# A change to a kernel

A Trainium2 kernel in Tile. Each change is traced through the code before it is run; then its result is given, and at the end why.

## The inputs

From the reference program:

~~~python
D_MODEL = 1024
BATCH = 1
SEQ = 512
DEPTH = 1
N_META = 16
CHUNK = 128
PAD = CHUNK - N_META
RET_HEADS = 4
RET_DK = D_MODEL // RET_HEADS
RET_DV = 2 * RET_DK
SB_HEADS = D_MODEL // 64
SB_DH = 64
D_FF = -(-8 * D_MODEL // (3 * 256)) * 256
ROPE_BASE = 10000.0
NORM_EPS = 1e-6
GN_EPS = 1e-5
PROJ_SPLIT = (
    RET_HEADS * RET_DK,
    RET_HEADS * RET_DK,
    RET_HEADS * RET_DV,
    RET_HEADS * RET_DV,
    SB_HEADS * SB_DH,
    SB_HEADS * SB_DH,
    SB_HEADS * SB_DH,
    D_MODEL,
    D_MODEL,
)
PROJ_WIDTH = sum(PROJ_SPLIT)
kernel_name = "hybrid_retention_stickbreaking_block"
_drawn_inputs = setup_inputs
def setup_inputs(seed: int = 0) -> dict:
    key = jax.random.key(seed)
    ks = jax.random.split(key, 12)
    f32 = jnp.float32
    nrm = lambda k, shape, fan: jax.random.normal(k, shape, f32) * (fan ** -0.5)
    gain = lambda k: 1.0 + 0.02 * jax.random.normal(k, (DEPTH, D_MODEL), f32)
    return {
        "x": jax.random.normal(ks[0], (BATCH, SEQ, D_MODEL), f32),
        "meta_tokens": jax.random.normal(ks[1], (N_META, D_MODEL), f32),
        "w_in": nrm(ks[2], (DEPTH, D_MODEL, PROJ_WIDTH), D_MODEL),
        "w_ret_out": nrm(ks[3], (DEPTH, RET_HEADS * RET_DV, D_MODEL), RET_HEADS * RET_DV),
        "w_sb_out": nrm(ks[4], (DEPTH, SB_HEADS * SB_DH, D_MODEL), SB_HEADS * SB_DH),
        "w_out": nrm(ks[5], (DEPTH, D_MODEL, D_MODEL), D_MODEL),
        "w_ffn_in": nrm(ks[6], (DEPTH, D_MODEL, 2 * D_FF), D_MODEL),
        "w_ffn_out": nrm(ks[7], (DEPTH, D_FF, D_MODEL), D_FF),
        "norm_mix_pre": gain(ks[8]),
        "norm_mix_post": gain(ks[9]),
        "norm_ffn_pre": gain(ks[10]),
        "norm_ffn_post": gain(ks[11]),
    }
def setup_inputs(seed=0):
    import zlib
    import numpy as np
    out = dict(_drawn_inputs(seed))
    spreads = {}
    factors = {'norm_mix_post': 3.466, 'norm_ffn_pre': 3.518, 'norm_ffn_post': 4.904}
    for name, (base, spread) in spreads.items():
        noise = np.random.default_rng([zlib.crc32(name.encode()), seed]).standard_normal(out[name].shape)
        drawn = base * np.exp(spread * noise) if base else spread * noise
        out[name] = __import__('jax').numpy.asarray(drawn.astype(out[name].dtype))
    for name, factor in factors.items():
        out[name] = (out[name] * factor).astype(out[name].dtype)
    return out
~~~

## The kernel

This version passes the check below. Parts that the changes do not touch are left out, as marked.

~~~python
from contextlib import ExitStack
import numpy as np
import concourse.bass as bass
import concourse.tile as tile
from concourse import mybir
from concourse.masks import make_identity
from concourse._compat import with_exitstack
F32 = mybir.dt.float32
F32R = mybir.dt.float32r
AF = mybir.ActivationFunctionType
ALU = mybir.AluOpType
PSUM = bass.MemoryType.PSUM
P = 128
NM = 16
T = 512
L = NM + T
NT = T // P
D = 1024
KD = D // P
RH, DK, DV = 4, 256, 512
# ... lines 21 to 23 left out
O_RQ, O_RK, O_RV, O_RG = 0, 1024, 2048, 4096
O_SQ, O_SK, O_SV, O_GA, O_GB = 6144, 7168, 8192, 9216, 10240
LS = "left"
RS = "right"
# ... lines 28 to 46 left out
):
# ... lines 48 to 54 left out
    ps_a = ps_ac.enter_context(tc.tile_pool(name="ps_a", bufs=2, space=PSUM))
    def bank_p():
        return ps_p.tile([P, 512], F32, tag="p", name="pp")
    def bank_a():
        return ps_a.tile([P, 2, 512], F32, tag="a", name="pa")
# ... lines 60 to 62 left out
    wraw = ctx.enter_context(tc.tile_pool(name="wraw", bufs=2, side=LS, reuse_waits="tile"))
    wun = ctx.enter_context(tc.tile_pool(name="wun", bufs=5, side=LS, reuse_waits="tile"))
# ... lines 65 to 75 left out
    def lo_of(lo, src, hi):
        nc.vector.tensor_tensor(lo, src, hi.bitcast(F32), op=ALU.subtract)
    def split(hi, lo, src):
        nc.scalar.activation(hi, src, AF.Copy)
        lo_of(lo, src, hi)
    def load_units(src, kn, cn, views, wun=wun):
        raw = wraw.tile([P, kn, cn], F32, tag="raw", name="raw")
        nc.sync.dma_start(raw, src.rearrange("(k p) c -> p k c", p=P))
        res = []
        for ks, kl, cs, cl in views:
            wh = wun.tile([P, kl, cl], F32R, tag="wh", name="wh")
            wl = wun.tile([P, kl, cl], F32R, tag="wl", name="wl")
            split(wh, wl, raw[:, ks : ks + kl, cs : cs + cl])
# ... lines 89 to 93 left out
    def feat_mm(dst, unit, xh, xl, kn=KD):
        wh, wl = unit
# ... lines 96 to 99 left out
    def tok_mm(dst, units, xh, xl, first=True, last=True, k0=0):
        n = sum(u[0].shape[1] for u in units)
        i = 0
        for wh, wl in units:
            for kk in range(wh.shape[1]):
                k = k0 + i
                mm(dst, xh(k), wh[:, kk, :], start=(first and i == 0), stop=False)
                mm(dst, xh(k), wl[:, kk, :], start=False, stop=False)
                i += 1
                mm(dst, xl(k), wh[:, kk, :], start=False, stop=(last and i == n))
    def rstd_of(dst, ss, eps, scale, n=P):
        nc.vector.tensor_scalar(dst, ss, scale, eps, op0=ALU.mult, op1=ALU.add)
        nc.gpsimd.tensor_tensor(dst, dst, nhalf[:n], op=ALU.pow)
    H, KH = T // 2, KD // 2
    class Tokens:
        def __init__(self, xT, xL, off, h=H):
            self.xT, self.xL, self.off, self.h, self.sums = xT, xL, off, h, {}
        def quarter(self, i, j):
            k, t = slice(KH * i, KH * (i + 1)), slice(self.off + self.h * j, self.off + self.h * (j + 1))
            return self.xT[:, k, t], self.xL[:, k, t]
        def combine_rows(self, pool, temps):
            th = pool.tile([P, 4, KH, self.h], F32R, name="th", bufs=1)
            tl = pool.tile([P, 4, KH, self.h], F32R, name="tl", bufs=1)
# ... lines 123 to 143 stand in the diff
            t1, t2, t3, t4, u1, u3 = temps
            def differ(eng, dst, p, q, tmp):
                eng.tensor_tensor(dst, p[0], q[0], op=ALU.subtract)
                eng.tensor_tensor(tmp, p[1], q[1], op=ALU.subtract)
                eng.tensor_tensor(dst, dst, tmp, op=ALU.add)
            def less(eng, dst, p, t):
                eng.tensor_tensor(dst, p[0], t, op=ALU.subtract)
                eng.tensor_tensor(dst, dst, p[1], op=ALU.add)
            differ(nc.vector, t1, b12, b11, u1)
            differ(nc.gpsimd, t3, b22, b12, u3)
            less(nc.vector, t2, b22, t1)
            less(nc.vector, t4, b21, t2)
            for n, t in ((2, t2), (3, t3), (1, t1), (4, t4)):
                th = pool.tile([P, KH, H], F32R, name=f"th{n}", bufs=1)
                tl = pool.tile([P, KH, H], F32R, name=f"tl{n}", bufs=1)
                split(th, tl, t)
                self.sums[n] = (th, tl)
        def operand(self, name):
            h, l = self.quarter(int(name[1]) - 1, int(name[2]) - 1) if name[0] == "b" else self.sums[int(name[1])]
            return (lambda k: h[:, k, :]), (lambda k: l[:, k, :])
    PRODUCTS = [("a11", "b11"), ("a12", "b21"), ("s2", "t2"), ("s3", "t3"), ("s1", "t1"), ("s4", "b22"), ("a22", "t4")]
    def wun_split(v, low=None):
        wh = wun.tile([P, v.shape[1], v.shape[2]], F32R, tag="wh", name="wh")
        wl = wun.tile([P, v.shape[1], v.shape[2]], F32R, tag="wl", name="wl")
        nc.scalar.activation(wh, v, AF.Copy)
        (low or nc.vector).tensor_tensor(wl, v, wh.bitcast(F32), op=ALU.subtract)
        return wh, wl
    def feat_quarters(src, sums):
        raw = wraw.tile([P, KD, 2 * P], F32, tag="raw", name="raw")
# ... lines 173 to 178 left out
        nc.gpsimd.tensor_tensor(S1, A21, A22, op=ALU.add)
# ... lines 180 to 182 left out
        f, g = slice(0, KH), slice(KH, KD)
        a, b, c, d = wun_split(raw[:, :, 0:P]), wun_split(x), wun_split(y), wun_split(A22)
        cut = lambda u, k: (u[0][:, k, :], u[1][:, k, :])
        return dict(a11=cut(a, f), a12=cut(a, g), s2=cut(b, f), s3=cut(b, g), s1=cut(c, f), s4=cut(c, g), a22=d)
    def quarters_in_place(*srcs, low=None):
        raw = wraw.tile([P, KD, 2 * P], F32, tag="raw", name="raw")
# ... lines 189 to 194 left out
        nc.gpsimd.tensor_tensor(A22, A21, A22, op=ALU.add)
# ... lines 196 to 199 left out
        f, g = slice(0, KH), slice(KH, KD)
        at = lambda u, k: (u[0][:, k, :], u[1][:, k, :])
        return dict(a11=at(a, f), a12=at(a, g), s2=at(b, f), s4=at(b, g), s3=at(c, f), s1=at(c, g), a22=d)
    def tok_quarters(src, sums=None):
        raws = []
        for i in range(2):
            raw = wraw.tile([P, KH, 512], F32, tag="raw", name="raw")
# ... lines 207 to 213 left out
        if sums is None:
            u["a22"] = wun_split(A22)
            nc.gpsimd.tensor_tensor(A22, A21, A22, op=ALU.add)
# ... lines 217 to 219 left out
            u["s2"], u["s3"], u["s1"], u["s4"] = [wun_split(a) for a in (A11, A21, A22, A12)]
# ... lines 221 to 224 left out
        nc.gpsimd.tensor_tensor(A21, A21, A22, op=ALU.add)
        nc.gpsimd.tensor_tensor(x, A21, A11, op=ALU.subtract)
        nc.gpsimd.tensor_tensor(A12, A12, x, op=ALU.subtract)
        u["s2"], u["s3"], u["s1"] = wun_split(x), wun_split(y), wun_split(A21)
        u["s4"], u["a22"] = wun_split(A12), wun_split(A22)
        return u
    def seven(product, bank1, bank2, ub, after=lambda n: None):
# ... lines 232 to 234 left out
        nc.scalar.activation(ub[:, 1, :], p1, AF.Copy)
# ... lines 236 to 239 left out
        nc.vector.tensor_tensor(ub[:, 0:2, :], p, ub[:, 1:2, :].to_broadcast([P, 2, n]), op=ALU.add)
        p = bank1()
        product(3, p)
        nc.vector.tensor_tensor(ub[:, 2, :], p, ub[:, 1, :], op=ALU.add)
        p = bank1()
        product(4, p)
        nc.vector.tensor_tensor(ub[:, 1:4:2, :], p.rearrange("p (o n) -> p o n", o=1).to_broadcast([P, 2, n]), ub[:, 1:3, :], op=ALU.add)
# ... lines 247 to 250 left out
        nc.vector.tensor_tensor(ub[:, 1:3, :], p, ub[:, 1:3, :], op=ALU.add)
    def feat_seven(u, tok, ub):
# ... lines 253 to 255 left out
        one = iter([bank_p, bank_p, lambda: bank_a()[:, 0, :]])
        seven(product, lambda: next(one)()[:, :H], lambda: bank_b().rearrange("p (a b) -> p a b", a=2), ub)
    def tok_seven(u, tok, ub, **kw):
        def product(n, dst):
# ... lines 260 to 262 left out
            for s in range(2):
                ts_ = slice(s * P, (s + 1) * P)
                tok_mm(dst[:, s * 256 : (s + 1) * 256], [(wh, wl)], lambda k: xh(k)[:, ts_], lambda k: xl(k)[:, ts_])
        one = iter([bank_p, bank_p, bank_b])
        seven(product, lambda: next(one)(), bank_a, ub, **kw)
    hpool = ctx.enter_context(ExitStack())
    hn = hpool.enter_context(tc.tile_pool(name="hn", bufs=1, side=LS, reuse_waits="tile"))
    hT = hn.tile([P, KD, L], F32R, name="hT")
    hL = hn.tile([P, KD, L], F32R, name="hL")
    xm = hn.tile([P, KD, 48], F32R, name="xm")
    def xtok(k):
        return hT[:, k, NM:]
    def ltok(k):
        return hL[:, k, NM:]
# ... lines 277 to 279 left out
        for wh, wl in units:
# ... lines 281 to 286 left out
    mS_d = spill.tile([P, KD, T], F32, name="mS_d")
    gb_d = spill.tile([P, KD, T], F32, name="gb_d")
    ga_d = spill.tile([P, NGE, T], F32, name="ga_d")
    H2 = L // 2
    wide_c = ExitStack()
    wide_p = wide_c.enter_context(tc.tile_pool(name="wide", bufs=1, side=LS, reuse_waits="tile"))
    wide = Tokens(hT, hL, 0, H2)
    s2y = ExitStack()
    ypool = s2y.enter_context(tc.tile_pool(name="ypool", bufs=1, side=RS, reuse_waits="tile"))
    ysb = ypool.tile([P, KD, T], F32, name="ysb")
    class Work:
        def __init__(self):
            self.items, self.cur, self.units = [], None, {}
        def add(self, load, steps, due):
            self.items.append((load, steps, due))
        def step(self):
            while True:
                if self.cur is None:
                    if not self.items:
                        return 0
                    load, steps, self.due = self.items.pop(0)
                    if id(load) not in self.units:
                        self.units[id(load)] = load()
                    self.cur = steps(self.units.pop(id(load)))
# ... lines 311 to 319 left out
    def merge(main, work, cols):
        pieces = list(main)
        total = sum(w for w, _ in pieces)
        owed = 0.0
        for w, fn in pieces:
            fn()
            owed += cols * w / total
            while owed > 0:
                n = work.step()
# ... lines 329 to 331 left out
    def feat_steps(dst, unit, xh, xl, kn=KD):
        wh, wl = unit
        for k in range(kn):
            mm(dst, wh[:, k, :], xh(k), start=(k == 0), stop=False)
            mm(dst, wh[:, k, :], xl(k), start=False, stop=False)
            mm(dst, wl[:, k, :], xh(k), start=False, stop=(k == kn - 1))
            yield 3 * xh(k).shape[-1]
    def tok_steps(dst, units, xh, xl):
        n = sum(u[0].shape[1] for u in units)
        k = 0
        for wh, wl in units:
            for kk in range(wh.shape[1]):
# ... lines 344 to 347 left out
                yield 3 * wh.shape[-1]
    with tc.tile_pool(name="s2", bufs=2, side=RS, reuse_waits="tile") as s2:
        mask = s2.tile([P, L], F32, name="mask", bufs=1)
        nc.gpsimd.memset(mask, 0.0)
        nc.gpsimd.tensor_copy(mask[:, T - P + NM :], ident)
# ... lines 353 to 356 left out
        for i in range(NS):
            t = s2.tile([P, L + 2], F32, name=f"sm{i}", bufs=1)
            nc.gpsimd.memset(t[:, L : L + 2], 0.0)
            sms.append(t)
        for i in range(2):
            am = s2.tile([48, T], F32R, name=f"am{i}", bufs=1)
            nc.gpsimd.memset(am.bitcast(F32), 0.0)
            ams.append(am)
            vm = s2.tile([48, 4, P], F32R, name=f"vm{i}", bufs=1)
# ... lines 366 to 368 left out
        class Values:
            def __init__(self, c):
                self.c = c
            def load(self):
                c = self.c
                src = w_in[:, O_SV + 256 * c : O_SV + 256 * (c + 1)]
                self.vt = vts[c] = s2.tile([P, NT, 4, P], F32R, tag="vt", name="vt")
                self.units = load_units(src, KD, 256, [(0, 4, 0, 256), (4, 4, 0, 256)])
            def part(self, js):
                vt = self.vt
                for j in js:
                    ps = bank_p()[:, :256]
                    t0 = NM + j * P
                    yield from tok_steps(ps, self.units, lambda k: hT[:, k, t0 : t0 + P], lambda k: hL[:, k, t0 : t0 + P])
                    pv = ps.rearrange("p (h d) -> p h d", h=4)
                    split(vt[:, j, :, 0:DH], vt[:, j, :, DH:], pv)
            def tail(self, bank=bank_p):
                ps = bank()[:48, :256]
                k = 0
                for wh, wl in self.units:
                    for kk in range(4):
                        mm(ps, xm[:, k, :], wh[:, kk, :], start=(k == 0), stop=False)
                        mm(ps, xm[:, k, :], wl[:, kk, :], start=False, stop=(k == KD - 1))
                        k += 1
                        yield 2 * 256
                vs = s2.tile([NM, 256], F32, tag="vs", name="vs", bufs=1)
                nc.scalar.activation(vs, ps[32:48], AF.Copy)
                nc.vector.tensor_tensor(vs, ps[0:16], vs, op=ALU.add)
                vv = vs.rearrange("p (h d) -> p h d", h=4)
                vm = vms[self.c % 2]
                split(vm[0:16, :, 0:DH], vm[0:16, :, DH:], vv)
                nc.scalar.activation(vm[32:48, :, :], vm[0:16, :, :].bitcast(F32), AF.Copy)
            def whole(self):
                def steps(_):
                    yield from self.part(range(NT))
                    yield from self.tail()
# ... lines 405 to 471 stand in the diff
            qs, kd, kl = qks[p]
            q, kk = qs[hd], kd[hd]
            hs = slice(0, 64) if hd == 0 else slice(64, 128)
            n = NM + (i + 1) * P
            r0 = L - n
            ts_ = slice(i * P, (i + 1) * P)
            z = bank_a()
            if n > 512:
                for h in range(2):
                    cs = slice(264 * h, 264 * (h + 1))
                    mm(z[:, h, :264], q[:, ts_], kk[:, cs], start=True, stop=False)
                    mm(z[:, h, :264], q[hs, ts_], kl[hs, cs], start=False, stop=True)
                zv = z[:, :, :264]
                o3 = lambda t: t.rearrange("p (a b) -> p a b", a=2)
            else:
                zv = z[:, 0, :n]
                mm(zv, q[:, ts_], kk[:, :n], start=True, stop=False)
                mm(zv, q[hs, ts_], kl[hs, :n], start=False, stop=True)
# ... lines 490 to 492 left out
            nc.scalar.activation(o3(sm[:, r0:L]), zv, AF.Sigmoid, scale=-0.125)
            sp = s2.tile([P, n], F32, tag=f"sp{i}", name="sp", bufs=2)
            nc.scalar.activation(o3(sp), zv, AF.Sigmoid, scale=0.125)
            rev = sm[:, r0:L][:, ::-1]
            nc.vector.tensor_tensor_scan(rev, rev, mask[:, r0:][:, ::-1], 0.0, op0=ALU.mult, op1=ALU.max)
            nc.vector.tensor_tensor(sp, sp, sm[:, r0 + 1 : L + 1], op=ALU.mult)
            return sp
        def turn_meta(hd, att):
            am = ams[hd]
            pt = bank_b()
            for i in range(NT):
                turned(pt[:NM, i * P : (i + 1) * P], att[i][:, 0:NM], ident)
            nc.scalar.activation(am[0:16, :], pt[:NM, :], AF.Copy)
            lo_of(am[32:48, :], pt[:NM, :], am[0:16, :])
        def turn(j, att):
            w = T - j * P
            pt = bank_b()
            for i in range(j, NT):
                turned(pt[:, (i - j) * P : (i - j + 1) * P], att[i][:, NM + j * P : NM + (j + 1) * P], ident)
            ah = s2.tile([P, w], F32R, tag=f"ah{j}", name="ah", bufs=1 + (j > 1))
            al = s2.tile([P, w], F32R, tag=f"al{j}", name="al", bufs=1 + (j > 1))
            split(ah, al, pt[:, :w])
            return ah, al
        def values(p, hd, aT):
            hl = (2 * p + hd) % 4
            vt, vm, am = vts[p // 2], vms[(p // 2) % 2], ams[hd]
            y = bank_b()
            mm(y, vm[:, hl, :], am, start=True, stop=False)
            for n, j in enumerate((3, 2, 1, 0)):
                for t in range(2):
                    mm(y[:, j * P :], vt[:, j, hl, :], aT[j][t], start=False, stop=(n == NT - 1 and t == 1))
            a, b = (slice(0, 64), slice(64, 128)) if hd == 0 else (slice(64, 128), slice(0, 64))
            nc.scalar.activation(ysb[a, p, :], y[b], AF.Copy)
            nc.vector.tensor_tensor(ysb[a, p, :], y[a], ysb[a, p, :], op=ALU.add)
# ... lines 527 to 540 left out
                (1.0, z, 0, 3), (1.0, z, 0, 2), (0.8, z, 0, 1), (0.8, z, 0, 0),
                (1.0, z, 1, 3), (0.5, t, 0, 3), (0.5, t, 0, 2), (1.0, z, 1, 2), (1.0, t, 0, 1), (0.8, z, 1, 1),
                (1.2, tm, 0, 0), (1.2, t, 0, 0), (1.4, z, 1, 0), (0.8, pv, 0, 0),
                (0.5, t, 1, 3), (0.7, t, 1, 2), (1.0, t, 1, 1), (1.2, tm, 1, 0), (1.6, t, 1, 0), (0.5, pv, 1, 0),
            ]
            head = [(3.0, nop, 0, 0)] if p == 0 else []
            return [(w, lambda fn=fn, hd=hd, i=i: fn(hd, i)) for w, fn, hd, i in head + seq]
        NPAIR = SH // 2
        grow = s2.tile([KD, P], F32, name="grow", bufs=1)
        gcol = s2.tile([P, KD], F32, name="gcol", bufs=1)
        xts = [ysb[:, 2 * i : 2 * i + 2, :].rearrange("p a b -> p (a b)") for i in range(NT)]
        xts.append(xts[0])
        gps = bank_a()
        def xload(i):
            if i == NT:
                nc.sync.dma_start(xts[i][:NM], meta)
            else:
                nc.sync.dma_start(xts[i], x[i * P : (i + 1) * P, :])
        def innorm(i):
# ... lines 560 to 566 stand in the diff
            for j in range(2):
                hx = s2.tile([P, 512], F32, tag=("qa", "qb")[j], name="hx")
                cs = slice(512 * j, 512 * (j + 1))
                nc.vector.scalar_tensor_tensor(hx[:n], xt[:n, cs], ss[:n], gps[:n, j, :], op0=ALU.mult, op1=ALU.mult)
                pt = bank_b().rearrange("p (a b) -> p a b", a=4)
                for a in range(4):
                    turned(pt[:, a, :n], hx[:n, a * P : (a + 1) * P], ident[:n, :n])
                ks = slice(4 * j, 4 * j + 4)
                split(hT[:, ks, c0 : c0 + n], hL[:, ks, c0 : c0 + n], pt[:, :, :n])
        nc.sync.dma_start(grow, g_mix_pre.rearrange("o (k p) -> (o k) p", p=P))
        xload(0)
        pg = bank_b()
        turned(pg[:, :KD], grow, ident[:KD, :KD])
        nc.scalar.activation(gcol, pg[:, :KD], AF.Copy)
        for k in range(KD):
            turned(gps[:, k // 4, (k % 4) * P : (k % 4 + 1) * P], gcol[:, k : k + 1].to_broadcast([P, P]), ident)
        vals = [Values(0), Values(1)]
        innorm(0)
        vals[0].load()
        xload(1)
        vals[1].load()
        innorm(1)
        for i in range(2, NT + 1):
            xload(i)
        work = Work()
        qk_work(work, 0)
        for j in range(NT):
            for v in vals:
                for _ in v.part((j,)):
                    pass
            if j + 2 <= NT:
                innorm(j + 2)
        nc.vector.memset(xm[:, :, 16:32].bitcast(F32), 0.0)
# ... lines 600 to 606 stand in the diff
                pass
        work.settle(-1)
        pinned[0] = True
        QUEUE = ["q1", "b0", "q2", "b2", "q3", "v2", "q4", "b4", "q5", "v3", "q6", "b6", "q7", "a0", "a2"]
        COLS = [43000] * 8
        for i, e in enumerate(QUEUE):
            n = int(e[1])
            if e[0] == "q":
                qk_work(work, n)
            elif e[0] == "v":
                work.add(*Values(n).whole(), 2 * n - 1)
            else:
                gate_work(work, *((O_GB, n, gb_d) if e[0] == "b" else (O_GA, n, ga_d)), NPAIR)
        for p in range(NPAIR):
            merge(pair(p), work, COLS[p])
            work.settle(p)
        work.settle(NPAIR)
    pinned[0] = False
# ... lines 625 to 627 left out
    tokens = Tokens(hT, hL, NM)
    with tc.tile_pool(name="s3", bufs=2, side=RS, reuse_waits="tile") as s3:
        heads = Tokens(None, None, 0)
        q_of = lambda i, j: ysb[:, KH * i : KH * (i + 1), H * j : H * (j + 1)]
        own = {}
        for i, j in ((0, 0), (1, 0), (1, 1)):
            own[i, j] = [s3.tile([P, KH, H], F32R, name=f"y{n}{i}{j}", bufs=1) for n in "hl"]
        heads.quarter = lambda i, j: own[i, j]
        split(*own[0, 0], q_of(0, 0))
        split(*own[1, 0], q_of(1, 0))
        th, tl = [s3.tile([P, 4, KH, H], F32R, name=n, bufs=1) for n in ("yth", "ytl")]
        for n in range(4):
            heads.sums[n + 1] = (th[:, n], tl[:, n])
        sub = lambda eng, d, p, q: eng.tensor_tensor(d, p, q, op=ALU.subtract)
        for k in range(KH):
            t = s3.tile([P, 4, H], F32, tag="t", name="t")
            b11, b12, b21, b22 = [q_of(i, j)[:, k, :] for i in range(2) for j in range(2)]
            t1, t2, t3, t4 = [t[:, n, :] for n in range(4)]
            sub(nc.vector, t1, b12, b11)
            sub(nc.gpsimd, t3, b22, b12)
            sub(nc.vector, t2, b22, t1)
            sub(nc.vector, t4, b21, t2)
# ... lines 650 to 656 stand in the diff
            nc.sync.dma_start(gb, gb_d[:, f : f + 2, :])
            ub = s3.tile([P, 2, T], F32, tag="ub", name="ub")
            feat_seven(u, heads, ub.rearrange("p f (t n) -> p (f t) n", t=2))
            nc.vector.tensor_tensor(ub, ub, gb, op=ALU.mult)
            nc.sync.dma_start(mS_d[:, f : f + 2, :], ub)
            if f == 0:
                tokens.combine_rows(tpool, temps)
    s2y.close()
    s4c = ExitStack()
    RT = 3
    s4 = s4c.enter_context(tc.tile_pool(name="s4", bufs=2, side=RS, reuse_waits="tile"))
    s4.tile([P, L], F32R, tag="qk", name="qk", bufs=8)
    cosT = s4.tile([P, L], F32, name="cosT", bufs=1)
    sinT = s4.tile([P, L], F32, name="sinT", bufs=1)
    nc.scalar.dma_start(cosT, rot[0])
    nc.scalar.dma_start(sinT, rot[1])
    xm2 = s4.tile([P, KH, 48], F32R, name="xm2", bufs=1)
    nc.vector.memset(xm2[:, :, 16:32].bitcast(F32), 0.0)
    rvm = s4.tile([80, DV], F32R, name="rvm", bufs=1)
    nc.vector.memset(rvm.bitcast(F32), 0.0)
    smt = s4.tile([80, T], F32R, name="smt", bufs=1)
    nc.vector.memset(smt.bitcast(F32), 0.0)
    for j in range(NT):
        for n in ("sh", "sl"):
            s4.tile([P, T - j * P], F32R, tag=f"{n}{j}", name=n, bufs=1)
    s4.tile([P, L], F32, tag="dec", name="dec", bufs=1)
    s4.tile([P, 4, 512], F32, tag="ub", name="ub", bufs=1)
    s4.tile([P, NT, DV], F32, tag="g", name="g", bufs=1)
    acc = s4.tile([P, KD, T], F32, name="acc", bufs=1)
# ... lines 686 to 688 left out
    xd = s4.tile([P, L], F32, tag="rt", name="xd", bufs=RT)[:, : 2 * KH * NM].rearrange("p (a b c) -> p a b c", a=2, b=KH)
    for i, t in enumerate((hT, hL)):
        nc.vector.tensor_tensor(xd[:, i], t[:, KH:KD, 0:NM].bitcast(F32), t[:, 0:KH, 0:NM].bitcast(F32), op=ALU.subtract)
    nc.vector.tensor_tensor(xd[:, 0], xd[:, 0], xd[:, 1], op=ALU.add)
    split(xm2[:, :, 0:16], xm2[:, :, 32:48], xd[:, 0])
    def tok_units(src, wun=wun):
        us = []
        kt = src.shape[0] // P
        for k in range(0, kt, 4):
            kn = min(4, kt - k)
            us += load_units(src[k * P : (k + kn) * P, :], kn, 512, [(q, 2, 0, 512) for q in range(0, kn, 2)], wun)
        return us
    def rv_proj(h):
        u = tok_quarters(w_in[:, O_RV + DV * h : O_RV + DV * (h + 1)], s4 if h else None)
        ub = s4.tile([P, 4, 512], F32, tag="ub", name="ub", bufs=1)
        vs = s4.tile([P, L], F32, tag="rt", name="vs", bufs=RT)[:NM, :DV]
        def meta_part(n):
            c = 0 if n == 1 else 1
            ps, cs = bank_b()[:48, :256], slice(256 * c, 256 * (c + 1))
# ... lines 708 to 712 left out
            nc.scalar.activation(vs[:, cs], ps[32:48], AF.Copy)
            nc.vector.tensor_tensor(vs[:, cs], ps[0:16], vs[:, cs], op=ALU.add)
        tok_seven(u, tokens, ub, after=meta_part)
        vh = s4.tile([P, NT, DV], F32R, tag="vh", name="vh", bufs=1)
        vl = s4.tile([P, NT, DV], F32R, tag="vl", name="vl", bufs=1)
        for q in range(4):
            c, t = q // 2, q % 2
            dst = lambda v: v[:, 2 * t : 2 * t + 2, 256 * c : 256 * (c + 1)]
            split(dst(vh), dst(vl), ub[:, q, :].rearrange("p (a b) -> p a b", a=2))
        split(rvm[0:16, :], rvm[64:80, :], vs)
        nc.scalar.activation(rvm[32:48, :], rvm[0:16, :].bitcast(F32), AF.Copy)
        return [(vh[:, j, :], vl[:, j, :]) for j in range(NT)]
    def rotate(x1, x2, c, s, shp, hl):
        def tmp():
            t = s4.tile([P, L], F32, tag="rt", name="rt", bufs=RT)
            return shp(t)
        t1, t2 = tmp(), tmp()
        nc.vector.tensor_tensor(t1, x1, c, op=ALU.mult)
        nc.vector.tensor_tensor(t2, x2, s, op=ALU.mult)
        nc.vector.tensor_tensor(t1, t1, t2, op=ALU.subtract)
        split(*hl[0], t1)
        t3, t4 = tmp(), tmp()
        nc.vector.tensor_tensor(t3, x1, s, op=ALU.mult)
        nc.vector.tensor_tensor(t4, x2, c, op=ALU.mult)
        nc.vector.tensor_tensor(t3, t3, t4, op=ALU.add)
        split(*hl[1], t3)
    def qk_tile():
        return s4.tile([P, L], F32R, tag="qk", name="qk", bufs=8)
    def ret_qk(h):
        uq = feat_quarters(w_in[:, O_RQ + DK * h : O_RQ + DK * (h + 1)], s4)
        pq = s4.tile([P, 4, H], F32, tag="ub", name="pq", bufs=1)
        feat_seven(uq, tokens, pq)
        pq = pq.rearrange("p (a b) c -> p a (b c)", a=2)
        q = [(qk_tile(), qk_tile()) for _ in range(2)]
        idf = lambda t: t[:, :T]
        rotate(pq[:, 0, :], pq[:, 1, :], cosT[:, NM:], sinT[:, NM:], idf, [(a[:, :T], b[:, :T]) for a, b in q])
        uk = feat_units(w_in[:, O_RK + DK * h : O_RK + DK * (h + 1)])
        pks = []
        for e in range(2):
            pk = bank_a()
            for i in range(2):
                cs = slice(264 * i, 264 * (i + 1))
                feat_mm(pk[:, i, :264], uk[e], lambda k: hT[:, k, cs], lambda k: hL[:, k, cs])
            pks.append(pk[:, :, :264])
        k = [(qk_tile(), qk_tile()) for _ in range(2)]
        two = lambda t: t.rearrange("p (a b) -> p a b", a=2)
        rotate(pks[0], pks[1], two(cosT), two(sinT), two, [(two(a), two(b)) for a, b in k])
        return q, k
    def ret_scores(h, q, k):
        st = []
        dec = s4.tile([P, L], F32, tag="dec", name="dec", bufs=1)
# ... lines 764 to 766 left out
        for e in range(2):
            for a, b in ((0, 0), (0, 1), (1, 0)):
                mm(pb[:NM], k[e][a][:, 0:NM], q[e][b][:, :T], start=(n == 0), stop=(n == 5))
                n += 1
        tm = s4.tile([P, T], F32, tag="rt", name="tm", bufs=RT)
        nc.vector.tensor_tensor(tm[:NM], pb[:NM], dec[0:NM, NM:], op=ALU.mult)
        split(smt[0:16, :], smt[32:48, :], tm[:NM])
        nc.scalar.activation(smt[64:80, :], smt[0:16, :].bitcast(F32), AF.Copy)
        for j in range(NT):
            w = T - j * P
            pb = bank_b()
            n = 0
            for e in range(2):
                for a, b in ((0, 0), (0, 1), (1, 0)):
                    mm(pb[:, :w], k[e][a][:, NM + j * P : NM + (j + 1) * P], q[e][b][:, j * P : T], start=(n == 0), stop=(n == 5))
                    n += 1
            tm = s4.tile([P, T], F32, tag="rt", name="tm", bufs=RT)
# ... lines 784 to 786 left out
            split(sh, sl, tm[:, :w])
            st.append((sh, sl))
        return st
    def ret_pv(h, st, vts, us, gts):
        for i in range(NT):
            y = bank_b()
            mm(y, smt[:, i * P : (i + 1) * P], rvm, start=True, stop=False)
            for j in range(i + 1):
                cs = slice((i - j) * P, (i - j + 1) * P)
# ... lines 796 to 810 left out
        ub = s4.tile([P, 4, 512], F32, tag="ub", name="ub", bufs=1)
# ... lines 812 to 818 left out
    def ret_T(gts):
        yT = []
        for e in range(4):
# ... lines 822 to 825 left out
            split(a[:, :T], b[:, :T], pt)
            yT.append((a[:, :T], b[:, :T]))
        return yT
    def ret_out(h, yT, done):
        for c in range(2):
            src = w_ret_out[DV * h : DV * (h + 1), 512 * c : 512 * (c + 1)]
            us = load_units(src, 4, 512, [(0, 4, 0, 256), (0, 4, 256, 256)])
            for f in range(4 * c, 4 * c + 4):
                wh, wl = us[(f % 4) // 2]
                fs = slice((f % 2) * P, (f % 2 + 1) * P)
                ps = bank_p()
                feat_mm(ps, (wh[:, :, fs], wl[:, :, fs]), lambda k: yT[k][0], lambda k: yT[k][1], 4)
                done(f, ps)
    def first(f, ps):
        nc.scalar.activation(acc[:, f, :], ps, AF.Copy)
    def add(f, ps):
        nc.vector.tensor_tensor(acc[:, f, :], ps, acc[:, f, :], op=ALU.add)
    vts = rv_proj(0)
    for h in range(RH):
        q, k = ret_qk(h)
        us = tok_quarters(w_in[:, O_RG + DV * h : O_RG + DV * (h + 1)], s4)
        st = ret_scores(h, q, k)
        gts = ret_gate(us)
        ret_pv(h, st, vts, us, gts)
        yT = ret_T(gts)
        if h + 1 < RH:
            vts = rv_proj(h + 1)
            ret_out(h, yT, first if h == 0 else add)
        else:
            gall = [s4.tile([P, 4, T], F32, tag=t, name="ga", bufs=1) for t in ("vh", "vl")]
            ga = [gall[f // 4][:, f % 4, :] for f in range(KD)]
            base = []
            for f in range(0, KD, 2):
                mb = s4.tile([P, 2, T], F32, tag="st", name="mb")
                nc.sync.dma_start(mb, mS_d[:, f : f + 2, :])
                base += [mb[:, 0, :], mb[:, 1, :]]
                def gate(f):
                    nc.vector.tensor_tensor(acc[:, f, :], acc[:, f, :], ga[f], op=ALU.mult)
                    nc.vector.tensor_tensor(acc[:, f, :], acc[:, f, :], base[f], op=ALU.add)
                if f < NGE:
                    nc.sync.dma_start(gall[f // 4][:, f % 4 : f % 4 + 2, :], ga_d[:, f : f + 2, :])
                else:
                    u = quarters_in_place(w_in[:, O_GA + P * f : O_GA + P * (f + 2)])
                    ub = s4.tile([P, 4, H], F32, tag="ub", name="ub", bufs=1)
                    feat_seven(u, tokens, ub)
                    nc.scalar.activation(gall[f // 4][:, f % 4 : f % 4 + 2, :].rearrange("p f (t n) -> p (f t) n", t=2), ub, AF.Sigmoid)
                gate(f), gate(f + 1)
            def merge(f, ps):
                t = s4.tile([P, L], F32, tag="rt", name="mg", bufs=RT)[:, :T]
                nc.vector.tensor_tensor(t, ps, ga[f], op=ALU.mult)
                nc.vector.tensor_tensor(t, t, acc[:, f, :], op=ALU.add)
                split(hT[:, f, NM:], hL[:, f, NM:], t)
# ... lines 878 to 881 left out
    h2 = s6.tile([P, NT, D], F32, name="h2")
# ... lines 883 to 885 left out
    nT = n2.tile([P, KD, T], F32R, name="nT")
    nL = n2.tile([P, KD, T], F32R, name="nL")
    with tc.tile_pool(name="s6w", bufs=4, side=RS, reuse_waits="tile") as s6w, tc.tile_pool(
        name="s6t", bufs=2, side=RS, reuse_waits="tile"
    ) as s6t:
        gpost = s6t.tile([P, D], F32, name="gpost", bufs=1)
        gffn = s6t.tile([P, D], F32, name="gffn", bufs=1)
        us = [tok_units(w_out[:, 0:512]), tok_units(w_out[:, 512:1024], wun=s6w)]
        nc.sync.dma_start(gpost, g_mix_post.to_broadcast([P, D]))
        for i in range(NT):
            nc.sync.dma_start(h2[:, i, :], x[i * P : (i + 1) * P, :])
        nc.sync.dma_start(gffn, g_ffn_pre.to_broadcast([P, D]))
# ... lines 898 to 900 left out
        def out_half(i, c):
            t0 = NM + i * P
            if c == 0:
                st[i] = (s6t.tile([P, D], F32, tag="mix", name="mix", bufs=3), [col("sc0"), col("sc1")])
            mix, sc = st[i]
            cs = slice(512 * c, 512 * (c + 1))
            ps = bank_b() if i < 2 and c == 0 else bank_p()
            tok_mm(ps, us[c], lambda k: hT[:, k, t0 : t0 + P], lambda k: hL[:, k, t0 : t0 + P])
# ... lines 909 to 911 left out
        def norms(i):
            mix, sc = st[i]
            ss, rs, r2 = col("ss"), col("rs"), col("r2")
            nc.vector.tensor_tensor(ss, sc[0], sc[1], op=ALU.add)
            rstd_of(rs, ss, 1e-6, 1.0 / D)
            sq2 = [col("s20"), col("s21")]
            for c in range(2):
                cs = slice(512 * c, 512 * (c + 1))
                nc.vector.scalar_tensor_tensor(h2[:, i, cs], mix[:, cs], rs, h2[:, i, cs], op0=ALU.mult, op1=ALU.add)
# ... lines 921 to 923 left out
            nc.vector.tensor_tensor(s2_, sq2[0], sq2[1], op=ALU.add)
            rstd_of(r2, s2_, 1e-6, 1.0 / D)
            for c in range(2):
                cs = slice(512 * c, 512 * (c + 1))
                nc.vector.scalar_tensor_tensor(mix[:, cs], h2[:, i, cs], r2, gffn[:, cs], op0=ALU.mult, op1=ALU.mult)
        def turn2(i):
            mix, _ = st[i]
            for j in range(2):
# ... lines 932 to 935 left out
                ks = slice(4 * j, 4 * j + 4)
                split(nT[:, ks, i * P : (i + 1) * P], nL[:, ks, i * P : (i + 1) * P], pt)
# ... lines 938 to 946 left out
        early = [bank_a() for _ in range(2)]
# ... lines 948 to 950 left out
        for cs in (slice(0, H), slice(H, T)):
# ... lines 952 to 956 left out
    gt = gp.tile([P, NPF, 4, H], F32, name="gt")
    tqa = gp.tile([P, NTA, 3, H], F32, name="tqa")
    t23 = {k: tqa[:, k, 0:2] for k in range(NTA)}
    t4s = {k: tqa[:, k, 2:3] for k in range(NTA)}
    def gate_sums(k, eng=nc.gpsimd):
        b11, b12, b21, b22 = [gt[:, k, i, :] for i in range(4)]
        t2, t3, t4 = t23[k][:, 0, :], t23[k][:, 1, :], t4s[k][:, 0, :]
        sub = lambda d, p, q: keep2(eng.tensor_tensor(d, p, q, op=ALU.subtract))
        sub(t3, b22, b12)
        sub(b12, b12, b11)
        sub(t2, b22, b12)
        sub(t4, b21, t2)
# ... lines 969 to 971 left out
    with tc.tile_pool(name="s7", bufs=2, side=RS, reuse_waits="tile") as s7:
        for f2 in range(NF // 2):
            if f2 == 0:
                for e in range(2):
                    f = 2 * f2 + e
                    ps = early[f]
                    s = s7.tile([P, T], F32, tag="ub", name="s")
# ... lines 979 to 983 left out
            qa, qb = [s7.tile([P, 4, H], F32, tag="ub", name="ub") for _ in range(2)]
            feat_seven(ua, ntok, qa)
            nc.scalar.activation(qa, qa, AF.Silu)
            feat_seven(ub_, ntok, qb)
            nc.vector.tensor_tensor(gt[:, f2], qb, qa, op=ALU.mult)
# ... lines 989 to 991 left out
    g0p = ctx.enter_context(tc.tile_pool(name="g0p", bufs=2, side=RS, reuse_waits="tile"))
    g0 = [g0p.tile([P, 4, H], F32R, tag="x", name=n) for n in ("gh0", "gl0")]
# ... lines 994 to 1000 left out
    with tc.tile_pool(name="s8", bufs=2, side=RS, reuse_waits="tile") as s8:
        gfin = s8.tile([P, D], F32, name="gfin", bufs=1)
        nc.scalar.dma_start(gfin, g_ffn_post.to_broadcast([P, D]))
        fo = s8.tile([P, NT, D], F32, name="fo", bufs=1)
        tq4 = s8.tile([P, NPF - NTA, 1, H], F32, name="tq4", bufs=1)
        pass_a, pass_b = ExitStack(), ExitStack()
        ta = pass_a.enter_context(tc.tile_pool(name="ta", bufs=1, side=RS, reuse_waits="tile"))
        tq23 = ta.tile([P, NPF - NTA, 2, H], F32, name="tq23")
# ... lines 1009 to 1012 left out
        part = [[] for _ in range(NT)]
        def square(i, cs):
            sc = col(f"s{len(part[i])}")
            part[i].append(sc)
            sq = s8.tile([P, 512], F32, tag="sq", name="sq", bufs=1)
            nc.scalar.activation(sq[:, : cs.stop - cs.start], fo[:, i, cs], AF.Square, accum_out=sc)
        def gained(i, cs, eng=nc.gpsimd):
            keep(eng.tensor_tensor(fo[:, i, cs], fo[:, i, cs], gfin[:, cs], op=ALU.mult))
        def rms(i):
            ss, rs = part[i][0], col("rs")
            for o in part[i][1:]:
                keep(nc.vector.tensor_tensor(ss, ss, o, op=ALU.add))
            keep(nc.vector.tensor_scalar(rs, ss, 1.0 / D, 1e-6, op0=ALU.mult, op1=ALU.add))
            keep2(nc.gpsimd.tensor_tensor(rs, rs, nhalf, op=ALU.pow))
            return rs
        def fin(i, rs, cols=(0, 1)):
            for c in cols:
                cs = slice(512 * c, 512 * (c + 1))
                keep(nc.vector.scalar_tensor_tensor(fo[:, i, cs], fo[:, i, cs], rs, h2[:, i, cs], op0=ALU.mult, op1=ALU.add))
                nc.sync.dma_start(out[i * P : (i + 1) * P, cs], fo[:, i, cs])
        raws, gs, ws = {}, {}, {}
        def gate_split(k, b):
            parts = (((gt[:, k, 0:2], (0, 4)), (t23[k], (2, 3))), ((gt[:, k, 2:4], (1, 5)), (t4s[k], (6,))))
            if b == 1 and k in LATE:
                r = late22[k]
                gs[k, 5] = r[:, 0, :], r[:, 1, :]
                split(*gs[k, 5], gt[:, k, 3])
                parts = None, ((gt[:, k, 2:3], (1,)), (t4s[k], (6,)))
            for i, (src, ms) in enumerate(parts[b]):
# ... lines 1042 to 1045 left out
                else:
                    gh = pool.tile([P, 2, H], F32R, tag="gh", name="gh", bufs=2)
                    gl = pool.tile([P, 2, H], F32R, tag="gl", name="gl", bufs=2)
                split(gh[:, :n], gl[:, :n], src)
                for j, m in enumerate(ms):
                    gs[k, m] = gh[:, j, :], gl[:, j, :]
        def last_sums(k):
            a11, s3, a12, a22 = [raws[k][:, i, :] for i in range(4)]
            keep2(nc.gpsimd.tensor_tensor(s3, a22, s3, op=ALU.subtract))
            keep2(nc.gpsimd.tensor_tensor(a11, a12, s3, op=ALU.subtract))
        def weights(k, b):
# ... lines 1057 to 1060 left out
                    raw = wraw.tile([P, 4, 512], F32, tag="raw", name="raw")
# ... lines 1062 to 1071 left out
            tt = lambda d, p, q, op: keep2(nc.gpsimd.tensor_tensor(d, p, q, op=op))
            vv = lambda d, p, q, op: nc.vector.tensor_tensor(d, p, q, op=op)
            if b == 0:
                x = g0p.tile([P, 2, 512], F32, tag="x", name="x") if kept else raw[:, 2:4, :]
                s1, s2 = x[:, 0, :], x[:, 1, :]
                tt(s1, a21, a22, ALU.add)
                vv(a21, a11, a21, ALU.subtract)
                (tt if k in POOLS else vv)(s2, a22, a21, ALU.subtract)
                u, v = wun_split(raw[:, 0:2, :]), wun_split(x)
                ws.setdefault(k, {}).update({0: at(u, 0), 3: at(u, 1), 4: at(v, 0), 2: at(v, 1)})
            else:
# ... lines 1083 to 1086 left out
                if k in LATE[1:]:
                    r = late4[k]
                    v = r[:, 0:1, :], r[:, 1:2, :]
                    split(*v, raw[:, 0:1, :])
# ... lines 1091 to 1093 left out
        def product(n, k, start, stop, ss=(0, 1)):
            (xh, xl), (wh, wl) = gs[k, n], ws[k][n]
            for s in ss:
                ts_ = slice(s * P, (s + 1) * P)
                for dst, cs in ps[n][s]:
                    mm(dst, xh[:, ts_], wh[:, cs], start=start, stop=False)
                    mm(dst, xh[:, ts_], wl[:, cs], start=False, stop=False)
# ... lines 1101 to 1106 left out
        for b in range(2):
            if b == 1:
# ... lines 1109 to 1113 left out
                for i in (1, 3):
                    two = g0p.tile([P, 2, 2, H], F32R, tag="x", name="late")
# ... lines 1116 to 1146 left out
            plus = lambda d, p, o: keep(nc.vector.tensor_tensor(d, p, o, op=ALU.add))
# ... lines 1148 to 1230 left out
~~~

## The check

Each version is built for the chip and then run in the instruction-level simulator with its race detector on. The run must end, and the outputs must be finite and agree with the reference within bounds. A version can fail by a data race, a semaphore race, a deadlock, NaN or inf, wrong values, a read of memory that it has not written, or a refusal by the build. The simulator fills memory that was never written with NaN and refuses most reads of bytes that still belong to an earlier tile. Tile gives a tile its slot at its first write; tiles of one tag take their slots in the order in which the code first writes them, while other ready work may be reordered; a deadlock over slots is found when the kernel is built.

## Change 1, to the kernel above

~~~diff
--- before.py
+++ after.py
@@ -123,21 +123,22 @@
             for n in range(4):
                 self.sums[n + 1] = (th[:, n], tl[:, n])
             for k in range(KH):
-                t, u = temps()
+                ta, tb, u = temps()
                 b11, b12, b21, b22 = [
                     [v[:, k, :].bitcast(F32) for v in self.quarter(i, j)] for i in range(2) for j in range(2)
                 ]
                 sub = lambda eng, d, p, q: eng.tensor_tensor(d, p, q, op=ALU.subtract)
                 add = lambda eng, d, p, q: eng.tensor_tensor(d, p, q, op=ALU.add)
-                t1, t2, t3, t4 = [t[:, n, :] for n in range(4)]
-                for eng, d, tmp, p, q in ((nc.vector, t1, u[:, 0, :], b12, b11), (nc.gpsimd, t3, u[:, 1, :], b22, b12)):
+                t1, t2, t3, t4 = ta[:, 0, :], ta[:, 1, :], tb[:, 0, :], tb[:, 1, :]
+                for eng, d, tmp, p, q in ((nc.vector, t1, u[0], b12, b11), (nc.gpsimd, t3, u[1], b22, b12)):
                     sub(eng, d, p[0], q[0])
                     sub(eng, tmp, p[1], q[1])
                     add(eng, d, d, tmp)
                 for d, p, q in ((t2, b22, t1), (t4, b21, t2)):
                     sub(nc.vector, d, p[0], q)
                     add(nc.vector, d, d, p[1])
-                split(th[:, :, k, :], tl[:, :, k, :], t)
+                split(th[:, 0:2, k, :], tl[:, 0:2, k, :], ta)
+                split(th[:, 2:4, k, :], tl[:, 2:4, k, :], tb)
         def combine(self, pool, temps):
             f32 = lambda b: (b[0].bitcast(F32), b[1].bitcast(F32))
             b11, b12, b21, b22 = [f32(self.quarter(i, j)) for i in range(2) for j in range(2)]
@@ -405,67 +406,80 @@
                 return self.load, steps
         qks = {}
         flat = lambda t: t.rearrange("p a b -> p (a b)")
-        def wide_seven(u, ub):
+        def wide_seven(u, done):
+            x = {}
             def product(n):
                 a, b = PRODUCTS[n]
                 ps = bank_p()[:, :H2]
                 yield from feat_steps(ps, u[a], *wide.operand(b), KH)
-                plus = lambda d, p, o: nc.vector.tensor_tensor(d, p, o, op=ALU.add)
+                plus = lambda d, o: nc.vector.tensor_tensor(x[d], ps, x[o], op=ALU.add)
+                if n in (0, 1, 3, 4):
+                    x[(1, 0, 0, 2, 3)[n]] = wide_tile()
                 if n == 0:
-                    nc.scalar.activation(ub[:, 1, :], ps, AF.Copy)
+                    nc.scalar.activation(x[1], ps, AF.Copy)
                 elif n == 4:
-                    plus(ub[:, 1:4:2, :], ps.rearrange("p (o n) -> p o n", o=1).to_broadcast([P, 2, H2]), ub[:, 1:3, :])
+                    plus(3, 2)
+                    plus(1, 1)
                 else:
-                    d, o = {1: (0, 1), 2: (1, 1), 3: (2, 1), 5: (1, 1), 6: (2, 2)}[n]
-                    plus(ub[:, d, :], ps, ub[:, o, :])
+                    plus(*{1: (0, 1), 2: (1, 1), 3: (2, 1), 5: (1, 1), 6: (2, 2)}[n])
+                if n in (1, 4, 5, 6):
+                    q = {1: 0, 4: 3, 5: 1, 6: 2}[n]
+                    done(q // 2, q % 2, x[q])
             for n in range(7):
                 yield from product(n)
         def wide_tile():
-            return s2.tile([P, 4, H2], F32, tag="ub", name="ub", bufs=1)
+            return s2.tile([P, H2], F32, tag="ub", name="ub", bufs=5)
+        PLAIN = 1
         def qk_work(work, p):
             def plain_load():
                 return [feat_units(w_in[:, o + P * p : o + P * (p + 1)])[0] for o in (O_SQ, O_SK)]
             def plain(us):
-                ub = wide_tile()
-                for i, t0, n in ((0, NM, T), (1, 0, H2), (1, H2, H2)):
-                    ps = bank_p()[:, :n]
-                    ts_ = slice(t0, t0 + n)
-                    yield from feat_steps(ps, us[i], lambda k: hT[:, k, ts_], lambda k: hL[:, k, ts_])
-                    nc.scalar.activation(ub[:, 2 * i : 2 * i + 2, :].rearrange("p a b -> p (a b)")[:, ts_], ps, AF.Copy)
-                parts(ub)
+                for i in range(2):
+                    for t in range(2):
+                        ps = bank_p()[:, :H2]
+                        ts_ = slice(H2 * t, H2 * (t + 1))
+                        yield from feat_steps(ps, us[i], lambda k: hT[:, k, ts_], lambda k: hL[:, k, ts_])
+                        part(i, t, ps)
             def load():
                 cols = [w_in[:, o + P * p : o + P * (p + 1)] for o in (O_SQ, O_SK)]
                 return quarters_in_place(*cols, low=nc.gpsimd)
             def steps(u):
-                ub = wide_tile()
-                yield from wide_seven(u, ub)
-                parts(ub)
-            def parts(ub):
-                pq, pk = [ub[:, 2 * i : 2 * i + 2, :].rearrange("p a b -> p (a b)") for i in range(2)]
-                pq = pq[:, NM:]
-                qa, qb = [s2.tile([P, T], F32R, tag=n, name=n) for n in ("qa", "qb")]
-                ka, kb, kl = [s2.tile([P, L], F32R, tag=n, name=n) for n in ("ka", "kb", "kl")]
-                nc.scalar.activation(qa[0:64], pq[0:64], AF.Copy)
-                nc.scalar.activation(ka[0:64], pk[0:64], AF.Copy)
-                nc.scalar.activation(ka[64:128], pk[0:64], AF.Copy)
-                nc.scalar.activation(kb[64:128], pk[64:128], AF.Copy)
-                nc.scalar.activation(kb[0:64], pk[64:128], AF.Copy)
-                nc.scalar.activation(qb[64:128], pq[64:128], AF.Copy)
-                lo_of(qa[64:128], pq[0:64], qa[0:64])
-                lo_of(kl[0:64], pk[0:64], ka[0:64])
-                lo_of(kl[64:128], pk[64:128], kb[64:128])
-                lo_of(qb[0:64], pq[64:128], qb[64:128])
-                qks[p] = [(qa, qb), (ka, kb), kl]
-            work.add(*((load, steps) if p else (plain_load, plain)), p - 1)
+                yield from wide_seven(u, part)
+            got = {}
+            def tiles(i):
+                if i not in got:
+                    n, m = (("qa", "qb"), T) if i == 0 else (("ka", "kb", "kl"), L)
+                    got[i] = [s2.tile([P, m], F32R, tag=a, name=a) for a in n]
+                    if len(got) == 2:
+                        qks[p] = [got[0], got[1][:2], got[1][2]]
+                return got[i]
+            def part(i, t, x):
+                a, b = slice(0, 64), slice(64, 128)
+                if i == 0:
+                    qa, qb = [v[:, H2 * t - NM * (t > 0) : H2 * (t + 1) - NM] for v in tiles(0)]
+                    v = x[:, NM * (t == 0) :]
+                    nc.scalar.activation(qa[a], v[a], AF.Copy)
+                    nc.scalar.activation(qb[b], v[b], AF.Copy)
+                    lo_of(qa[b], v[a], qa[a])
+                    lo_of(qb[a], v[b], qb[b])
+                else:
+                    ka, kb, kl = [v[:, H2 * t : H2 * (t + 1)] for v in tiles(1)]
+                    nc.scalar.activation(ka[a], x[a], AF.Copy)
+                    nc.scalar.activation(ka[b], x[a], AF.Copy)
+                    nc.scalar.activation(kb[b], x[b], AF.Copy)
+                    nc.scalar.activation(kb[a], x[b], AF.Copy)
+                    lo_of(kl[a], x[a], ka[a])
+                    lo_of(kl[b], x[b], kb[b])
+            work.add(*((load, steps) if p > PLAIN else (plain_load, plain)), p - 1)
         def gate_work(work, off, f, dst, due):
             def load():
                 return quarters_in_place(w_in[:, off + P * f : off + P * (f + 2)], low=nc.gpsimd)
+            def done(e, t, x):
+                v = x[:, NM * (t == 0) :]
+                nc.scalar.activation(v, v, AF.Sigmoid)
+                nc.sync.dma_start(dst[:, f + e, H2 * t - NM * (t > 0) : H2 * (t + 1) - NM], v)
             def steps(u):
-                ub = wide_tile()
-                yield from wide_seven(u, ub)
-                v = ub.rearrange("p (f a) b -> p f (a b)", f=2)[:, :, NM:]
-                nc.scalar.activation(v, v, AF.Sigmoid)
-                nc.sync.dma_start(dst[:, f : f + 2, :], v)
+                yield from wide_seven(u, done)
             work.add(load, steps, due)
         cnt = [0]
         def score(p, hd, i):
@@ -560,7 +574,7 @@
             n = NM if i == NT else P
             c0 = 0 if i == NT else NM + i * P
             xt = xts[i]
-            junk = wide_tile().rearrange("p a b -> p (a b)")[:, :D]
+            junk = bank_a().rearrange("p a b -> p (a b)")
             ss = cst.tile([P, 1], F32, name=f"ss{i}")
             nc.scalar.activation(junk[:n], xt[:n], AF.Square, accum_out=ss[:n])
             rstd_of(ss[:n], ss[:n], 1e-6, 1.0 / D, n)
@@ -600,7 +614,8 @@
         nc.vector.tensor_copy(xm[:, :, 0:16], hT[:, :, 0:NM].bitcast(F32))
         nc.vector.tensor_copy(xm[:, :, 32:48], hL[:, :, 0:NM].bitcast(F32))
         def temps():
-            return wide_tile(), s2.tile([P, L], F32, tag="sp3", name="tu", bufs=2).rearrange("p (a b) -> p a b", a=2)
+            two = [s2.tile([P, L], F32, tag=t, name="tt", bufs=2).rearrange("p (a b) -> p a b", a=2) for t in ("sp3", "kl")]
+            return *two, [wide_tile() for _ in range(2)]
         wide.combine_rows(wide_p, temps)
         for v in vals:
             for _ in v.tail(bank_b):
@@ -650,7 +665,8 @@
             split(th[:, :, k, :], tl[:, :, k, :], t)
         split(*own[1, 1], q_of(1, 1))
         def temps():
-            return s3.tile([P, 4, H], F32, tag="t", name="t"), s3.tile([P, 2, H], F32, tag="u", name="u")
+            t, u = s3.tile([P, 4, H], F32, tag="t", name="t"), s3.tile([P, 2, H], F32, tag="u", name="u")
+            return t[:, 0:2], t[:, 2:4], [u[:, i, :] for i in range(2)]
         for f in range(0, KD, 2):
             u = quarters_in_place(w_sb_out[:, P * f : P * (f + 2)], low=nc.gpsimd)
             gb = s3.tile([P, 2, T], F32, tag="gb", name="gb")
~~~

### Trace

1. The diff, hunk by hunk.
 - `combine_rows`: `temps()` now yields `ta, tb, u`. t1, t2 lie in `ta` and t3, t4 in `tb`; `u` is a list; one split becomes two.
 - `wide_seven`: four separate [P, 264] tiles in a dict `x`, plus a `done` callback per quarter.
 - `wide_tile`: tag `ub` goes from one [P, 4, 264] slot to five [P, 264] slots.
 - `qk_work`: `PLAIN = 1`, so p = 1 also takes the plain path. The plain path runs four 264-column groups and reads PSUM directly. Tags `qa`, `qb`, `ka`, `kb`, `kl` are filled by halves.
 - `gate_work`: a sigmoid and a DMA per quarter.
 - `innorm`: `junk` moves from SBUF to `bank_a()`.
 - Stage-2 `temps`: tags `sp3`, `kl` and two `ub` tiles. Stage-3 `temps`: slices of the same `t` and `u`.

2. `combine_rows`. `t1, t2, t3, t4 = ta[:, 0, :], ta[:, 1, :], tb[:, 0, :], tb[:, 1, :]`. The splits write `th[:, 0:2, k, :]` from `ta` and `th[:, 2:4, k, :]` from `tb`, so sums 1 and 2 come from t1, t2 and sums 3 and 4 from t3, t4, as before. All four are written before the splits: t1 and t3 in the first loop, t2 and t4 in the second. Stage 2 returns `*two, [..]`, three values, and each of `two` is [P, 528] viewed as [P, 2, 264]. Stage 3 has `t[:, 0:2]`, `t[:, 2:4]` and `[u[:, i, :] ...]`, of width H = 256, matching `self.h`. Shapes agree.

3. Slots for these temps. Per k, the first writes run `ta` (sp3), u0 (ub), `tb` (kl), u1 (ub). Four trips make 4 sp3, 4 kl and 8 ub tiles over 2, 2 and 5 slots. Trip 2 needs the slots of trip 0, whose last readers are the trip-0 splits and adds, all earlier in the code. Could a live `kl` of pair 0 hold a slot? `qk_work(work, 0)` only calls `work.add`. Its steps run at `work.settle(-1)`, printed after `wide.combine_rows`. Scores, which use sp3, come later still. The F32 view of a tag later used as F32R has the same 2112 bytes, and the later `kl` tiles are wholly rewritten: two halves of columns, both partition halves. Closed.

4. `wide_seven` by hand. `(1, 0, 0, 2, 3)[n]` gives n=0 → x1, n=1 → x0, n=3 → x2, n=4 → x3.
 - n=0: x1 = p0.
 - n=1: x0 = p1 + x1; done(0, 0).
 - n=2: x1 = p2 + x1.
 - n=3: x2 = p3 + x1.
 - n=4: x3 = p4 + x2, then x1 = p4 + x1; done(1, 1). The old strided add wrote 1 ← 1 and 3 ← 2: same sums.
 - n=5: x1 += p5; done(0, 1).
 - n=6: x2 += p6; done(1, 0).
 Does any `done` read a quarter that is altered later? x0 is untouched after n=1, x3 after n=4, x1 after n=5. Each source was written earlier. Each add has one PSUM input, which the Trainium skill (PSUM page) allows VectorE.

5. `ub` slots in the queue. One seven holds at most four tiles. The next seven's first tile takes the fifth, and its others take slots whose readers (casts, subtractions or a DMA) are already issued and wait on nothing newer. No cycle.

6. The halves. For q, t=0: destination `[0 : 248]`, source `x[:, 16:]`, 248 columns. t=1: destination `[248 : 512]`, source 264 columns. For k: 0:264 and 264:528. The plain path passes a PSUM slice of [:, :264] for token columns 0:264 and 264:528 of `hT`, so the NM skip is the same. `yield from feat_steps` ends before `ts_` changes, so the lambdas see the right slice.

7. Contents of `part`. qa[a] = hi of x[a], qa[b] = its remainder; qb is the mirror; ka and kb are doubled; kl[a] = x[a] − ka[a] and kl[b] = x[b] − kb[b]. All ten old operations are present. With `x` in PSUM, `lo_of` has one PSUM and one SBUF input. With `x` in SBUF, both inputs start at one partition, 0 or 64, so the different-quadrant hazard of two SBUF inputs is absent. ScalarE and VectorE both read the same bank in the plain path. That is a collision if simultaneous, and Tile serializes a same-bank pair of different engines within one tensor.

8. `qks[p]` is set when both groups exist, before all data is written. Can a score read early? `work.settle(p)` for due p−1 work runs before `pair(p)` is emitted, so every write precedes the reads in the code and Tile records them. `got` is made per call of `qk_work`, so no p sees another's tiles.

9. Does earlier allocation of `qa` (2 slots) meet readers not yet emitted? A wide item costs 7·4·792 = 22176 columns, a plain one 4·8·792 = 25344, a value item 28672, and each pair has 43000. Cumulative starts: q2 47520 (pair 1 begins at 43000), q3 91872 (pair 2 at 86000), q4 142720 (129000), q5 187072 (172000). v3 runs 209248 to 237920. q6 is 237920 to 260096 (pair 5 is 215000 to 258000; `settle(5)` finishes it), and q7 starts at 282272 in pair 6. Each q(n) begins after pair n−2 has been emitted whole, so the slot it takes has all its readers behind it. First writes in mid-item do not change this. q1 in pair 0 takes the second slot. v2 starts at 114048, inside pair 2, after pairs 0 and 1 that read `vts[0]`. v3 starts in pair 4, after `vts[1]`'s pairs 2 and 3.

10. The p = 1 plain load uses two units against the four `wun_split` tiles of a quarters load, and the same `wraw` tag. It reads `hT`/`hL`, still unchanged here. Prefetch lines of `Work` are left out; fewer units press less on five slots.

11. `gate_work`. dst columns 0:248 take `x[:, 16:]`, and 248:512 take 264 columns. `f + e` with e = q // 2 matches the old `(f a)` layout. The four DMAs cover all of `dst[:, f:f+2, :]`, which stage 3 reads as `gb_d[:, f : f + 2, :]`.

12. `junk = bank_a()...` is [P, 1024] fp32 over two banks, written by ScalarE, never read. ScalarE may write PSUM in a 4-byte dtype. The Trainium skill does not say a ScalarE write may not span banks; its ScalarE page gives a PSUM free-dimension maximum of 4K. Slots: `gps` holds one of two `ps_a` slots from before `innorm(0)` to `innorm(4)`. Each junk takes the other and is free once its Square ends; slots come from a free pool, so junk 1 to 4 reuse it. Do other `bank_a` users intervene? `part` uses `bank_p`, `turned` uses `bank_b`, `tail` is given `bank_b`. Later z groups begin with `start=True`. Closed.

13. Space. `ub` grows from 4224 to 5280 bytes, +1056. Visible stage-2 bytes per partition: hT+hL 33792, xm 1536, raw 16384, wun 40960, wide 33792, ysb 16384 = 142848. s2: mask 2112, am+vm 8192, vt 16384, vs 1024, qa/qb 8192, ka/kb/kl 12672, sp 10752, ah/al 13312, grow+gcol 544, ub 5280 = 78464. The sum is 221312, already over 208 KiB (212992), as was the passing version at 220256. The allocator's limit here must therefore be nearer 224 KiB (229376). That leaves 8064 for `NS` tiles of 2120 bytes and constants. `NS` is left out: with 3 the total is 227672, leaving 1704 bytes before a 512-byte `ident` and small columns; with 4, the passing version would reach 228736 plus the same constants, barely or not at all fitting. The total cannot be closed.

14. Weighing. Arithmetic, slot order and operands all close. The riskiest new access is the two-bank Square into `bank_a` beside the held `gps`, closed by the second slot and by no other `bank_a` user before the scores. The remaining doubt is 1056 bytes of SBUF with `NS` unseen. The forecast is that the version passes.

Verdict before the run: it passes the check (chance of passing: 80 in 100).

### Result

The version passed the check.

## Why change 1 passed

A near version deadlocked:

~~~text
DeadlockException: Deadlock detected!
Tile tt_496 (needed by I-501, InstTensorTensor from kernel.py::130) is waiting for a slot of tag 'vt' of pool 's2' (bufs=2); all of that tag's slots are held by vt_157, vt_169.
Tile tu_525 (needed by I-530, InstTensorTensor from kernel.py::130) is waiting for a slot of tag 'sp3' of pool 's2' (bufs=2); all of that tag's slots are held by tu_497, tu_511.
Tile pa_867 (needed by I-868, InstMatmult from kernel.py::73) is waiting for a slot of tag 'a' of pool 'ps_a' (bufs=2); all of that tag's slots are held by pa_794, pa_848.
[cut]
~~~

From that version to this one (the hunks that bear on the fault; 4 others are left out):

~~~diff
--- before.py
+++ after.py
@@ -614,6 +615,6 @@
         nc.vector.tensor_copy(xm[:, :, 32:48], hL[:, :, 0:NM].bitcast(F32))
         def temps():
-            t = s2.tile([P, 4 * H2], F32, tag="vt", name="tt", bufs=2)
-            return t.rearrange("p (a b) -> p a b", a=4), s2.tile([P, L], F32, tag="sp3", name="tu", bufs=2).rearrange("p (a b) -> p a b", a=2)
+            two = [s2.tile([P, L], F32, tag=t, name="tt", bufs=2).rearrange("p (a b) -> p a b", a=2) for t in ("sp3", "kl")]
+            return *two, [wide_tile() for _ in range(2)]
         wide.combine_rows(wide_p, temps)
         for v in vals:
~~~

The easiest place to break was the scratch of `wide.combine_rows(wide_p, temps)`. It runs when both value tiles are already filled by `v.part((j,))` and still awaited by pairs 0 to 3. The near version put its `tt` tile on tag `vt`, `bufs=2`. The message says `tt_496` waits while `vt_157` and `vt_169` hold both slots. By their name these are the tiles of `Values(0)` and `Values(1)`, the only two loaded before the combine, whose last readers, `mm(y[:, j * P :], vt[:, j, hl, :], ...)`, stand after the combine.

The loop closes through `sp3`: `tu_525` waits behind `tu_497` and `tu_511`, which cannot be released while the `tt` tiles have no slot. The scores that lead to the `vt` readers first write their own `sp3` tiles later in the code. This chain is likely; the cut message does not print all of it.

The line that keeps this version right takes `("sp3", "kl")` plus `[wide_tile() for _ in range(2)]`. At that point no score has written `sp3`, no `part` has written `kl`, and `ub` has five slots. Every holder is an earlier combine tile, whose readers precede the next trip.

The deciding rule, from the message and the stated slot rules: a tile's first write waits while all of its tag's slots are held, and none of them ever frees if the readers of every holder in turn wait on work that stands behind that write, such as a later first write of the same tag.

The trace in hindsight. The forecast was right. Step 3 decided it: 4 `sp3`, 4 `kl` and 8 `ub` tiles over 2, 2 and 5 slots, with no pair-0 `kl` yet written. It tested the tags in use and did not consider `vt`, which the near version shows to be fatal. Step 8 is false in "`settle(p)` for due p−1 work runs before `pair(p)` is emitted": `work.settle(p)` stands after `merge(pair(p), ...)`, and the call before pair p is `settle(p - 1)`, with `settle(-1)` for pair 0. Its conclusion stands. Step 13 guessed the allocator's limit with `NS` left out; the pass settles that the extra 1056 bytes fit. Step 10 rested on left-out prefetch lines. Step 12's two-bank Square passed the simulator; a chip run is not run.

To carry over. When scratch borrows a pool tag, list the tiles holding that tag's slots at the scratch's first write and check that at least one of the slots is free or has a holder whose readers do not wait on that write or on work that stands behind it in the code.
